# A change to a kernel

A Trainium2 kernel in raw Bass. Each change is traced through the code before it is run; then its result is given, and at the end why.

## The inputs

From the reference program:

~~~python
D_MODEL = 1024
BATCH = 1
SEQ = 128
DEPTH = 2
DEC_BATCH = 1
DEC_SEQ = 128
PAST_LEN = 128
GRID_W = 64
ROPE_BASE = 10000.0
HEAD_DIM = 64
A_HEADS = 6
A_KV_HEADS = 2
A_GROUP = A_HEADS // A_KV_HEADS
WINDOW = 128
WBLK = 128
B_HEADS = 4
NA_KH = 8
NA_KW = 16
C_HEADS = 6
C_Q_RANK = 256
C_KV_RANK = 128
C_NOPE = 64
C_ROPE = 32
C_V = 64
MIX_W = (A_HEADS + B_HEADS + C_HEADS) * HEAD_DIM
IN_WIDTHS = (A_HEADS * HEAD_DIM, A_KV_HEADS * HEAD_DIM, A_KV_HEADS * HEAD_DIM,
             B_HEADS * HEAD_DIM, B_HEADS * HEAD_DIM, B_HEADS * HEAD_DIM,
             C_Q_RANK, C_KV_RANK, C_ROPE)
IN_COLS = sum(IN_WIDTHS)
HEAD_SCALE = HEAD_DIM ** -0.5
C_SCALE = (C_NOPE + C_ROPE) ** -0.5
QBLK = 128
N_EXPERTS = 64
TOP_K = 6
MOE_GROUPS = 8
MOE_TOPK_GROUPS = 4
D_EXPERT = 256
D_SHARED = 256
ROUTED_SCALE = 2.5
MOE_BLK = 128
NEG = -1e30
EPS = 1e-6
kernel_name = "hybrid_dit_prefix_step"
~~~

The reference program's inputs, by name, type and shape:

~~~text
x_prompt: float32 [1, 128, 1024]
x_sample: float32 [1, 128, 1024]
cache_a_k: float32 [1, 2, 128, 2, 64]
cache_a_v: float32 [1, 2, 128, 2, 64]
cache_b_k: float32 [1, 2, 128, 4, 64]
cache_b_v: float32 [1, 2, 128, 4, 64]
cache_c_kv: float32 [1, 2, 128, 128]
cache_c_krope: float32 [1, 2, 128, 32]
c: float32 [1, 1024]
c_ctx: float32 [1024]
norm1_g: float32 [2, 1024]
norm2_g: float32 [2, 1024]
w_ada: float32 [2, 1024, 6144]
b_ada: float32 [2, 6144]
w_in: float32 [2, 1024, 1824]
a_sink: float32 [2, 6]
b_rpb: float32 [2, 4, 15, 31]
c_q_norm_g: float32 [2, 256]
c_w_uq: float32 [2, 256, 576]
c_kv_norm_g: float32 [2, 128]
c_w_ukv: float32 [2, 128, 768]
w_out: float32 [2, 1024, 1024]
router_w: float32 [2, 1024, 64]
router_bias: float32 [2, 64]
exp_w_gate: float32 [2, 64, 1024, 256]
exp_w_up: float32 [2, 64, 1024, 256]
exp_w_down: float32 [2, 64, 256, 1024]
sh_w_gate: float32 [2, 1024, 256]
sh_w_up: float32 [2, 1024, 256]
sh_w_down: float32 [2, 256, 1024]
final_norm_g: float32 [1024]
~~~

## The kernel

This version passes the check below. Parts that the changes do not touch are left out, as marked.

~~~python
from contextlib import ExitStack
import numpy as np
import concourse.bass as bass
from concourse import mybir
F32 = mybir.dt.float32
BF16 = mybir.dt.bfloat16
I32 = mybir.dt.int32
ALU = mybir.AluOpType
ACT = mybir.ActivationFunctionType
AX = mybir.AxisListType
P = 128
DEPTH, D, T = 2, 1024, 128
# ... lines 13 to 25 left out
GRID_W, NA_KH, NA_KW = 64, 8, 16
# ... lines 27 to 73 left out
C_ROT64, C_ROT32, C_MASK, C_ID, C_UP = 0, 64, 96, 224, 352
C_CUM, C_TIE, C_SLOT, C_PART, C_EVEN, C_KEY, C_CAP, C_OVER, C_PLACE, C_COLS = 480, 608, 672, 800, 801, 817, 818, 882, 886, 950
def constants():
    t = np.arange(T)
    row, col = (t // GRID_W).astype(np.float32), (t % GRID_W).astype(np.float32)
    k = np.zeros((P, C_COLS), np.float32)
    for at, dim in ((C_ROT64, HD), (C_ROT32, CR)):
        n = dim // 4
        inv = (np.float32(10000.0) ** (-np.arange(n, dtype=np.float32) / np.float32(n))).astype(np.float32)
        ang = np.concatenate([row[:, None] * inv, col[:, None] * inv], axis=-1).astype(np.float32)
# ... lines 84 to 89 left out
    k[:, C_ID:C_ID + P] = np.eye(P)
    k[:, C_UP:C_UP + P] = np.triu(np.ones((P, P)), 1)
    k[:E, C_CUM:C_CUM + E] = np.triu(np.ones((E, E)))
    k[:E, C_CUM + E:C_CUM + 2 * E] = np.triu(np.ones((E, E)), 1)
    k[:, C_TIE:C_TIE + 64] = np.tril(np.ones((GROUPS, GROUPS)), -1).reshape(1, 64)
# ... lines 95 to 106 left out
def backbone(nc, I, consts, skew, rows, O):
    y_prompt, y_sample, new_ak, new_av, new_bk, new_bv, new_ckv, new_kr = O
    ctx = ExitStack()
    with ctx:
# ... lines 111 to 135 left out
        tbl = sb("tbl", [P, C_COLS])
        ones = sb("ones", [P, P])
# ... lines 138 to 228 left out
        sht = moe_view([2, NG * T])
        shift_rows = kt_buf[:, KEYT * KH * T - NG * D:]
        x1g = kt_buf[:, 0:KD * NG * T].rearrange("p (c n) -> p c n", c=KD)
        last_gains = heads[:, 0:D]
        root = rdiag
        row16, row2 = rdiag[0:16, 0, :], rdiag[0:2, 1, :]
        by_expert = ada_sb[0:E, 0:4 * T]
        beyond = rdiag[:].rearrange("p g n -> p (g n)")[0:E, 0:2 * T]
        ps = ctx.enter_context(nc.psum_tensor("ps", [P, 8, 512], F32))
        ident = tbl[:, C_ID:C_ID + P]
        xview = ps[:, 0:4, :].rearrange("p b (c n) -> p (b c) n", c=2)
        cache_ak, cache_av = cache[:, 0:128], cache[:, 128:256]
        cache_bk, cache_bv = cache[:, 256:512], cache[:, 512:768]
        cache_ckv, cache_kr = cache[:, 768:896], cache[:, 896:928]
        ADA_K = ((0, 3), (3, 6), (6, 8))
        ada_late = [[(0, 1), (0, 2), (1, 0)], [(1, 1), (1, 2)]]
        ada_first = [0, len(ada_late[0])]
        ada_at = [[(-1, 0, 1), (2, 3, 4)], [(-1, 1, 3)]]
        WIN_K = ((0, 2), (2, 4), (4, 6), (6, 7), (7, 8))
        NWIN = len(WIN_K)
        SPLIT_K = ((0, 6), (6, 8))
        opening = [("split", 0, 0), ("split", 0, 1), ("in", 0), ("in", 1), ("split", 1, 0), ("split", 1, 1),
                   ("in", 2), ("in", 3), ("in", 4)]
        opening_at = {("split", 0, 0): 0, ("split", 0, 1): SLOT, ("in", 0): SLOT + 2048, ("in", 1): 3 * SLOT,
                      ("split", 1, 0): 2 * SLOT, ("split", 1, 1): 3 * SLOT + 2 * IN_COLS,
                      ("in", 2): 0, ("in", 3): 2 * IN_COLS, ("in", 4): SLOT}
        opened = [("opening", q) for q in range(NSLOT + 2)]
        tail = [("out", 0), ("out", 1)]
        entries = [(opened if l == 0 else [("in", i) for i in range(NWIN)])
                   + [("ada", *a, i) for a in ada_late[l] for i in range(3)] + tail for l in range(DEPTH)]
        first, behind = [0], []
        for es in entries:
            behind.append(first[-1] + len(es))
            first.append(behind[-1] + NSLOT - 1)
        slots = [{e: (first[l] + i) % NSLOT for i, e in enumerate(es)} for l, es in enumerate(entries)]
        s_const = sem("s_const")
        s_x = sem("s_x")
        s_vec, s_more_vec = sem("s_vec"), sem("s_more_vec")
        s_small = sem("s_small")
        s_skew, s_bias = sem("s_skew"), sem("s_bias")
        s_rows, s_shift = sem("s_rows"), sem("s_shift")
        s_ring = [sem(f"s_ring{q}") for q in range(NSLOT)]
        s_chunk = [sem(f"s_chunk{c}") for c in range(NCH + ONCE)]
        s_open = {ent: s_chunk[j] for j, ent in enumerate(opening)}
# ... lines 273 to 276 left out
        s_set = sem("s_set")
        s_dve, s_act = sem("s_dve"), sem("s_act")
        names = ("xt_t", "xt_c", "vec_t", "cols_c", "ctanh", "csilu", "half_mm", "half_d", "half_t", "first_sq", "ada_mm", "ada_c", "ada_t", "ada_add", "win_mm", "mod", "sq", "ssq", "ms", "zl_mm", "rs", "rdiag", "rs_mm",
                 "hn", "ht_d", "ht_a", "z_mm", "z_d", "z_a", "stat_d", "stat_a", "stat_r", "lat_d", "kcq_t",
# ... lines 281 to 287 left out
        S = {n: sem("s_" + n) for n in names}
# ... lines 289 to 302 left out
            return chunk(c).rearrange("p (k f) -> p k f", k=KD)
        def down_of(c):
            return chunk(c).rearrange("p (k d) -> p k d", k=2)
        sh_gate_up = heads[:].rearrange("p (g k f) -> p g k f", g=2, k=KD)
        sh_down = wide[:]
        def ring_count(l, ent):
            q = slots[l][ent]
            upto = [e for m in range(l) for e in entries[m] if slots[m][e] == q and e[0] != "opening"]
            upto += [e for e in entries[l][:entries[l].index(ent) + 1] if slots[l][e] == q and e[0] != "opening"]
            return 16 * len(upto)
        def load_of(part, i, e):
            return LOADS.index((part, i, e))
        def landed(l, n):
            c = chunk_of(l, n)
            upto = [LOADS[j] for m in range(l) for j in range(len(LOADS)) if chunk_of(m, j) == c]
            upto += [LOADS[j] for j in range(n + 1) if chunk_of(l, j) == c]
            return 16 * (sum(i >= 0 for part, i, e in upto) + sum(loads_of(ent) for j, ent in enumerate(opening) if j == c))
        def rows_of(l, i):
            at = opening_at["in", i] if l == 0 else slots[l]["in", i] * SLOT
# ... lines 322 to 328 stand in the diff
        def ada_count(ent):
            return [e for es in entries for e in es if e[0] == "ada"].index(ent) + 1
        score_groups = [(0, i, 4) for i in range(0, NH, 4)] + [(1, i, 2) for i in (0, 4, 2, 6, 8, 12, 10, 14)]
        NSG = len(score_groups)
        NPAIR = NSG // 2
        S_BANK, P_BANK = (0, 1, 2, 5), (3, 6)
        Y_BANK = (2, 6, 4, 5)
        def heads_of(n):
            t, h0, nh = score_groups[n]
            return TURN[h0:h0 + nh]
        def has_sink(n):
            return any(h < A_H for h in heads_of(n))
        def value_of(h, key_tile):
            if h < A_H:
                o = HD * (h // A_GROUP)
                return cache_av[:, o:o + HD] if key_tile == 2 else z[:, key_tile, O_VA + o:O_VA + o + HD]
            if h < A_H + B_H:
                o = HD * (h - A_H)
                return cache_bv[:, o:o + HD] if key_tile == 2 else z[:, key_tile, O_VB + o:O_VB + o + HD]
# ... lines 348 to 369 left out
        def copy_set(eng, n, on_act):
# ... lines 371 to 373 left out
            if kind == "kr":
                dst = kt[CN:CD, :, 1 + B_H // 2:, :]
                src = ps[CN:CD, bank, 0:KEYT * T].rearrange("p (i n) -> p i n", i=KEYT).unsqueeze(2)\
                    .to_broadcast([CR, KEYT, C_H, T])
            elif kind == "k":
# ... lines 379 to 385 left out
                src = ps[0:d, bank, 0:m * NG * T].rearrange("p (s t n) -> p s t n", s=m, t=NG)
            if on_act:
                eng.activation(dst, src, ACT.Copy, scale=scale).then_inc(S["qk_a"], 1)
            else:
                eng.tensor_scalar(dst, src, scale, None, ALU.mult).then_inc(S["qk_d"], 1)
        @block.sync
        def _(sp):
            sp.dma_start(wide[:, 0, :], I["x_prompt"][0]).then_inc(s_x, 16)
            sp.dma_start(wide[:, 1, :], I["x_sample"][0]).then_inc(s_x, 16)
            for ent in opening:
                if ent == ("in", 2):
                    sp.wait_ge(S["half_mm"], 1)
                if ent == ("in", 4):
                    sp.wait_ge(S["half_mm"], 2)
                if ent[0] == "split":
                    _, h, part = ent
                    k0, k1 = SPLIT_K[part]
                    for s in range(2):
                        o = s * D + h * 512
                        sp.dma_start(split_of(h, part)[:, :, s, :], I["w_ada"][0, k0 * P:k1 * P, o:o + 512]
# ... lines 406 to 411 stand in the diff
            for l in range(DEPTH):
                w_in, w_out = I["w_in"][l], I["w_out"][l]
                es = entries[l]
                for i, ent in enumerate(es):
                    if ent[0] == "opening":
                        continue
                    q = slots[l][ent]
                    dst = ring[:, q, :]
                    if i < NSLOT and l:
                        had = [LOADS[j] for j in range(len(LOADS) - NCH, len(LOADS))
                               if chunk_of(l - 1, j) < RCH and chunk_of(l - 1, j) // (SLOT // CHUNK) == q]
                        for part, signal in (("gate", "gl"), ("up", "gu"), ("down", "y1")):
                            steps = [step for p_, step, e in had if p_ == part]
                            if steps:
                                sp.wait_ge(S[signal], done - (STEPS - 1 - max(steps)))
                    if i >= NSLOT:
                        before = es[i - NSLOT]
                        if before[0] == "ada":
                            sp.wait_ge(S["ada_mm"], ada_count(before))
                        elif before[0] == "in":
                            sp.wait_ge(S["win_mm"], NWIN * l + before[1] + 1)
                        elif before == ("opening", 2):
                            sp.wait_ge(S["half_mm"], 3)
                        elif before == ("opening", 3):
                            sp.wait_ge(S["half_mm"], 4)
# ... lines 437 to 439 left out
                    if ent[0] == "ada":
                        _, al, third, part = ent
                        k0, k1 = ADA_K[part]
                        sp.dma_start(dst[:, 0:(k1 - k0) * 2048].rearrange("p (k n) -> p k n", k=k1 - k0),
                                     I["w_ada"][al, k0 * P:k1 * P, third * 2048:(third + 1) * 2048]
                                     .rearrange("(k p) n -> p k n", p=P)).then_inc(s_ring[q], 16)
                    elif ent[0] == "in":
                        k0, k1 = WIN_K[ent[1]]
                        sp.dma_start(rows_of(l, ent[1]), w_in[k0 * P:k1 * P, :].rearrange("(k p) n -> p k n", p=P)
                                     ).then_inc(s_ring[q], 16)
                    elif ent[0] == "out":
                        k0 = 4 * ent[1]
# ... lines 452 to 456 left out
                def load(part, e, c, there):
                    sp.dma_start(chunk(c),
                                 I["exp_w_" + part][l, e, :, :].rearrange("(p k) n -> p (k n)", p=P)
                                 ).then_inc(there, 16)
                def load_half(e, c, h, there):
                    sp.dma_start(down_of(c)[:, :, h * 512:(h + 1) * 512],
                                 I["exp_w_down"][l, e, :, h * 512:(h + 1) * 512].rearrange("(p k) n -> p k n", p=P)
                                 ).then_inc(there, 16)
                for n in range(RCH):
# ... lines 466 to 470 left out
                    if n == 6:
                        sp.wait_ge(S["pv"], NPAIR * (l + 1))
                        for g, name in enumerate(("sh_w_gate", "sh_w_up")):
                            sp.dma_start(sh_gate_up[:, g], I[name][l].rearrange("(k p) f -> p k f", p=P)
# ... lines 475 to 485 left out
                for i, (kind, u) in enumerate(ORDER):
                    if i == LOOP:
                        sp.wait_ge(S["more"], l + 1)
                        again = sp.value_load(xpairs[0:1, 0:1], min_val=1, max_val=XP_MAX)
                        with sp.Fori(0, again) as x:
                            e = [sp.value_load(xexp[0:1, bass.ds(2 * x + (AGAIN + q), 1)], min_val=0, max_val=E - 1)
                                 for q in range(2)]
                            for part in PARTS:
                                for part_b, step_b, _ in (last_use(load_of(part, -1, 0)), last_use(load_of(part, -1, 1))):
# ... lines 495 to 501 left out
                    if n > load_of("gate", i, 0):
                        continue
                    if i == DOWN_LOAD:
                        sp.wait_ge(S["gl"], steps_done(LOADS[NCH + 1][1]))
                        settle()
                        sp.dma_start(sh_down, I["sh_w_down"][l].rearrange("(k p) d -> p k d", p=P)).then_inc(s_shared, 16)
                    ids = []
                    waited = None
                    for part in PARTS:
                        halved = part == "down" and i == STEPS - 1
                        for e in range(FEW[kind]):
                            if n + e >= NCH + ONCE:
                                part_b, step_b, _ = last_use(n + e)
# ... lines 515 to 538 left out
        def _(pool):
            def small_loads(l):
                for dst, src in ((w_router[:], I["router_w"][l].rearrange("(k p) n -> p k n", p=P)),
                                 (rbias[:], I["router_bias"][l:l + 1, :].to_broadcast([P, E])),
                                 (kvg[:], I["c_kv_norm_g"][l:l + 1, :].to_broadcast([P, CKV])),
                                 (sink[:, 0:8].rearrange("p (j a) -> p j a", j=2)[:, :, 0:A_GROUP],
                                  I["a_sink"][l:l + 1, :].rearrange("o (j a) -> o j a", j=2)
                                  .to_broadcast([P, 2, A_GROUP]))):
                    pool.dma_start(dst, src).then_inc(s_small, 16)
            def attention_loads(l):
                for dst, src in ((w_uq, I["c_w_uq"][l].rearrange("(k p) n -> p k n", p=P)),
                                 (w_ukv, I["c_w_ukv"][l]),
                                 (cache_ak, I["cache_a_k"][0, l].rearrange("t h d -> t (h d)")),
                                 (cache_av, I["cache_a_v"][0, l].rearrange("t h d -> t (h d)")),
                                 (cache_bk, I["cache_b_k"][0, l].rearrange("t h d -> t (h d)")),
                                 (cache_bv, I["cache_b_v"][0, l].rearrange("t h d -> t (h d)")),
                                 (cache_ckv, I["cache_c_kv"][0, l]),
                                 (cache_kr, I["cache_c_krope"][0, l])):
                    pool.dma_start(dst, src).then_inc(s_small, 16)
            def bias_table(l):
                for h in range(B_H):
                    for r in range(3):
# ... lines 561 to 563 left out
                        src = I["b_rpb"][l, h, rr:rr + 1, :].to_broadcast([GRID_W, RPB_C])
                        pool.dma_start(out, src).then_inc(s_skew, 16)
            pool.memset(ones[:], 1.0).then_inc(s_set, 1)
            pool.memset(mhalf[:], -0.5).then_inc(s_set, 1)
            pool.memset(csilu[:], 0.0).then_inc(s_set, 1)
            pool.memset(sink[:], NEG).then_inc(s_set, 1)
            pool.memset(xg[:], 0.0).then_inc(s_set, 1)
            pool.memset(vec_rows[V_C:V_B, 1, :], 0.0).then_inc(s_set, 1)
            pool.wait_ge(s_set, 6)
            pool.dma_start(vec_rows[V_N2:V_QG, 0, :], I["norm2_g"][0].rearrange("(r p) -> r p", p=P)).then_inc(s_more_vec, 16)
            pool.dma_start(vec_rows[V_B:V_N1, 1, :], I["b_ada"][1].rearrange("(r p) -> r p", p=P)).then_inc(s_more_vec, 16)
            pool.dma_start(vec_rows[V_N1:V_N2, 1, :], I["norm1_g"][1].rearrange("(r p) -> r p", p=P)).then_inc(s_more_vec, 16)
            pool.dma_start(vec_rows[V_N2:V_QG, 1, :], I["norm2_g"][1].rearrange("(r p) -> r p", p=P)).then_inc(s_more_vec, 16)
            for l in range(DEPTH):
                pool.dma_start(vec_rows[V_QG:V_ROWS, l, :], I["c_q_norm_g"][l].rearrange("(r p) -> r p", p=P))\
# ... lines 579 to 582 left out
            for l in range(DEPTH):
                pool.wait_ge(S["ms"], 2 * l + 1)
                pool.tensor_tensor(rs[:], ms[:], mhalf[:, 0:NG], ALU.pow).then_inc(S["rs"], 1)
                if l == 0:
                    pool.wait_ge(S["half_mm"], 4)
# ... lines 588 to 607 left out
                    pool.dma_start(out[0, l].rearrange("t h d -> t (h d)"), z[:, 0, o:o + w]).then_inc(s_out, 16)
                pool.dma_start(new_kr[0, l], z[:, 0, O_KR:IN_COLS]).then_inc(s_out, 16)
                pool.wait_ge(S["lat_d"], l + 1)
                pool.dma_start(new_ckv[0, l], z[:, 0, O_CKV:O_KR]).then_inc(s_out, 16)
                pool.wait_ge(S["row_c"], l + 1)
                pool.dma_start(rows[0:1, :].rearrange("o (r n) -> (o r) n", r=16), row16).then_inc(s_rows, 16)
                pool.wait_ge(s_rows, 16 * (l + 1))
                pool.wait_ge(S["p_t"], NSG * (l + 1))
                pool.dma_start(shift_rows, rows[0:1, :].to_broadcast([P, NG * D])).then_inc(s_shift, 16)
                pool.wait_ge(S["ms"], 2 * l + 2)
                pool.tensor_tensor(rs[:], ms[:], mhalf[:, 0:NG], ALU.pow).then_inc(S["rs"], 1)
                if l + 1 < DEPTH:
                    pool.wait_ge(S["key"], l + 1)
                    small_loads(l + 1)
                    bias_table(l + 1)
            pool.wait_ge(S["sh_a"], 2 * DEPTH)
            pool.dma_start(last_gains, I["final_norm_g"].rearrange("(o n) -> o n", o=1).to_broadcast([P, D]))\
                .then_inc(s_more_vec, 16)
            pool.wait_ge(S["ms"], 2 * DEPTH + 1)
# ... lines 627 to 632 stand in the diff
            pe.wait_ge(s_x, 32)
            for h in range(2):
                for c in range(4 * h, 4 * h + 4):
                    for t in range(NG):
                        last = pe.transpose(xview[:, c, t * T:(t + 1) * T], wide[:, t, c * P:(c + 1) * P], ident)
                last.then_inc(S["xt_t"], 1)
            pe.wait_ge(s_vec, 16 * 2)
            pe.wait_ge(s_more_vec, 16 * 6)
            for l in range(DEPTH):
                last = pe.transpose(ps[:, 4, l * P:l * P + V_ROWS], vec_rows[:, l, :], ident[0:V_ROWS, 0:V_ROWS])
            last.then_inc(S["vec_t"], 1)
            def sq_before(n):
                return (0, 0, KD, KD + 4)[n - 1]
            def sum_squares(n, i, b):
                pe.wait_ge(S["sq"], sq_before(n) + i + 1)
                for k in (2 * i, 2 * i + 1):
                    last = squares_of(k, b)
                if i == 3:
                    last.then_inc(S["ssq"], 1)
            def squares_of(k, b):
                for g in range(NG):
                    o = (k % 4) * 256 + g * T
                    last = pe.matmul(ps[:, b, 2 * g:2 * g + 2], wide[:, k // 4, o:o + T], ones[:, 0:2],
                                     start=(k == 0 and g == 0), stop=(k == KD - 1), skip_group_check=True)
                return last
            def spread(n, b):
                pe.wait_ge(S["rdiag"], n)
                pe.matmul(ps[:, b, 256:512], ones[:], rdiag[:].rearrange("p g n -> p (g n)"),
                          start=True, stop=True).then_inc(S["rs_mm"], 1)
            def ada_part(l, third, part):
                ent = ("ada", *third, part)
# ... lines 664 to 666 left out
                pe.wait_ge(s_ring[slots[l][ent]], ring_count(l, ent))
                for k in range(*ADA_K[part]):
                    for q in range(4):
                        o = (k - ADA_K[part][0]) * 2048 + q * 512
                        last = pe.matmul(ps[32 * q:32 * q + 32, 7, :], csilu[:, k, :], ring[:, slots[l][ent], o:o + 512],
                                         start=(k == 0), stop=(k == KD - 1))
                last.then_inc(S["ada_mm"], 1)
            def ada_turn(n):
                pe.wait_ge(S["ada_c"], n + 1)
                for j in range(4):
                    last = pe.transpose(ps[:, 7, j * P:(j + 1) * P], ada_sb[:, j * P:(j + 1) * P], ident)
                last.then_inc(S["ada_t"], 1)
            def split_part(h, part):
                pe.wait_ge(s_open["split", h, part], 32)
                w = split_of(h, part)
                for k in range(*SPLIT_K[part]):
                    for q in range(4):
                        last = pe.matmul(ps[32 * q:32 * q + 32, 7, h * 256:(h + 1) * 256], csilu[:, k, :],
                                         w[:, k - SPLIT_K[part][0], q // 2, (q % 2) * 256:(q % 2 + 1) * 256],
                                         start=(k == 0), stop=(k == KD - 1))
                last.then_inc(S["half_mm"], 1)
            def split_turn(h):
                pe.wait_ge(S["half_d"], 2 * h + 1)
                for j in (2 * h, 2 * h + 1):
                    last = pe.transpose(ps[:, 6, j * P:(j + 1) * P], ada_sb[:, j * P:(j + 1) * P], ident)
                last.then_inc(S["half_t"], 1)
            def in_product(l, i, k, t, n):
# ... lines 694 to 725 stand in the diff
            done = xdone = 0
            done = xdone = 0
            for l in range(DEPTH):
                if l:
                    for i in range(4):
                        sum_squares(2 * l + 1, i, 5)
                    spread(2 * l + 1, 5)
                    pe.wait_ge(S["ht_d"], 2 * l + 1)
                for i in range(NWIN):
                    if l == 0 and i < 2:
                        continue
                    if l == 0:
                        pe.wait_ge(s_open["in", i], 16)
                    else:
                        pe.wait_ge(s_ring[slots[l]["in", i]], ring_count(l, ("in", i)))
                    for k in range(*WIN_K[i]):
                        if k == 1:
                            pe.wait_ge(S["ht_d"], 2 * l + 2)
# ... lines 744 to 747 left out
                        for t, n in order:
                            if (k, t, n) == (0, 1, 0):
                                pe.wait_ge(S["hn"], 2 * l + 1)
                            last = in_product(l, i, k, t, n)
                            if k == KD - 1:
                                if (t, n) == (1, 3):
                                    last.then_inc(S["zl_mm"], 1)
                                elif n == 2:
# ... lines 756 to 761 left out
                for t in range(NG):
                    for c in range(2):
                        last = pe.transpose(ps[:, 0, (2 * c + t) * T:(2 * c + t + 1) * T],
                                            z[:, t, O_CQ + c * P:O_CQ + (c + 1) * P], ident)
                last.then_inc(S["kcq_t"], 1)
                pe.wait_ge(s_small, 16 * 12 * (l + 1))
                for i in range(KEYT):
                    src = cache_ckv if i == 2 else z[:, i, O_CKV:O_KR]
                    last = pe.transpose(ps[:, 1, i * T:(i + 1) * T], src, ident)
# ... lines 771 to 795 left out
                def head_set(n):
# ... lines 797 to 800 left out
                    elif n % 2 == 0:
# ... lines 802 to 804 left out
                    if kind == "kr":
                        for i in range(KEYT):
                            src = cache[:, 768 + CKV - CN:928] if i == 2 else z[:, i, O_KR - CN:IN_COLS]
                            last = pe.transpose(ps[0:CD, bank, i * T:(i + 1) * T], src, ident)
                    elif kind == "k":
                        for s in range(1 + B_H // 2):
                            last = pe.transpose(ps[:, bank, s * T:(s + 1) * T], key_pair(s, i), ident)
                    elif kind == "q":
                        for a in range(i, min(i + 2, PAIRS)):
                            for t in range(NG):
                                o = ((a - i) * NG + t) * T
                                last = pe.transpose(ps[:, bank, o:o + T], pair_of(a, t), ident)
                    else:
                        for h in range(i, i + 2):
                            for t in range(NG):
                                o = ((h - i) * NG + t) * T
                                last = pe.transpose(ps[0:CD, bank, o:o + T], qc[:, t, h, :], ident)
# ... lines 822 to 847 left out
                def probs_by_key(n):
                    pe.wait_ge(S["norm"], NSG * l + n + 1)
                    for j in range(4):
                        last = pe.transpose(ps[:, P_BANK[n % 2], j * T:(j + 1) * T], pr[:, n % 2, j * T:(j + 1) * T], ident)
# ... lines 852 to 868 left out
                def shift_row():
                    pe.transpose(ps[0:16, 6, 0:P], modl[:, l, 24:24 + KD, :].rearrange("p c g -> p (c g)"), ident)
# ... lines 871 to 889 left out
                pe.matmul(ps[:, 6, 2 * P:3 * P], ones[0:2, :], row2, start=True, stop=True).then_inc(S["shr_mm"], 1)
# ... lines 891 to 937 left out
                for t in range(NG):
                    for c in range(KD):
                        pe.matmul(ps[:, 2 + 2 * t + c // 4, (c % 4) * P:(c % 4 + 1) * P], x1g[:, c, t * T:(t + 1) * T],
                                  ident, start=(c % 4 == 0), stop=False, is_transpose=True, skip_group_check=True)
# ... lines 942 to 950 left out
                pe.matmul(ps[:, 6, 0:E], tbl[:, C_UP:C_UP + P], mask[:, 0, :], start=True, stop=True)
                pe.matmul(ps[:, 6, E:2 * E], tbl[:, C_UP:C_UP + P], mask[:, 1, :], start=True, stop=False)
                pe.matmul(ps[:, 6, E:2 * E], ones[:], mask[:, 0, :], start=False, stop=True)\
                    .then_inc(S["pos_mm"], 1)
                for i in range(NG):
                    last = pe.matmul(ps[0:E, 7, 0:2], mask[:, i, :], ones[:, 0:2], start=(i == 0), stop=(i == 1))
                last.then_inc(S["cnt_mm"], 1)
                def order_experts():
                    pe.wait_ge(S["key"], l + 1)
                    pe.matmul(ps[0:E, 7, 64:128], ones[0:E, 0:E], kdiag[:], start=True, stop=True)\
                        .then_inc(S["key_mm"], 1)
                def list_experts():
                    pe.wait_ge(S["ohr"], l + 1)
                    pe.matmul(ps[0:1, 7, 128:128 + E], tbl[0:E, C_PART:C_PART + 1], ohr[:], start=True, stop=True)\
                        .then_inc(S["xid_mm"], 1)
                def slots_by_expert():
                    for i in range(4):
                        src = (pos1 if i < 2 else we)[:, i % 2, :]
                        last = pe.transpose(ps[0:E, 6, i * T:(i + 1) * T], src, ident)
# ... lines 970 to 983 left out
                def shared_by_feature():
                    for c in range(2):
                        last = pe.transpose(ps[:, 7, c * T:(c + 1) * T], act_[:, 1, c * P:(c + 1) * P], ident)
# ... lines 987 to 993 left out
                def count_units():
                    pe.wait_ge(S["nb"], l + 1)
                    pe.matmul(ps[0:XU, 7, 128:128 + 2 * E], nbb[:, 0:XU], tbl[0:E, C_CUM:C_CUM + 2 * E],
                              start=True, stop=True).then_inc(S["cum_mm"], 1)
                def units_by_expert():
                    pe.wait_ge(S["inr"], l + 1)
                    pe.transpose(ps[0:E, 7, 0:XU], inr[:], ident[0:XU, 0:XU]).then_inc(S["one_t"], 1)
                    pe.matmul(ps[:, 7, 64:64 + 2 * XU], ones[0:XU, :], diag[:], start=True, stop=True)\
# ... lines 1002 to 1019 left out
                def step(J, G, kind, i, extra=None, end=False):
# ... lines 1021 to 1038 left out
                    for part, signal, b in (("gate", "gl", 6), ("up", "gu", 7)):
                        if end and b == 7:
                            for _ in range(WARM_LAST):
                                pe.matmul(ps[:, 7, :], ident, tbl[:, 0:512], start=True, stop=True)
# ... lines 1043 to 1074 left out
                    for t in range(NG):
                        pe.transpose(ps[:, 7, t * T:(t + 1) * T], pickw[:, t, :], ident)
                    for c in range(2):
                        last = pe.transpose(ps[:, 7, 256 + c * P:256 + (c + 1) * P], act_[:, 0, c:DE:2], ident)
# ... lines 1079 to 1088 left out
                    for b in range(2):
# ... lines 1090 to 1108 left out
                        if b == 0 and i == SHARED[0] - 1:
                            spread(2 * l + 2, 7)
# ... lines 1111 to 1134 left out
                for _ in gather(done + (LOOP + l + 1)):
                    pass
                for i in range(LOOP, STEPS):
                    step(done + i, done + (i + l + 1), ORDER[i][0], i, end=(i == STEPS - 1))
                done = done + STEPS
            for i in range(4):
                pe.wait_ge(S["x2"], 4 * (DEPTH - 1) + i + 1)
                for t in range(NG):
                    for c in (2 * i, 2 * i + 1):
                        last = pe.transpose(ps[:, 4 + 2 * t + c // 4, (c % 4) * P:(c % 4 + 1) * P],
                                            xt[:, c, t * T:(t + 1) * T], ident)
                last.then_inc(S["x2_t"], 1)
        @block.scalar
        def _(act):
            own = [0]
            def then(ins):
                own[0] += 1
                ins.then_inc(s_act, 1)
                act.wait_ge(s_act, own[0])
            def squares(stream, at):
                for i in range(4):
                    act.wait_ge(stream, at + i + 1)
# ... lines 1157 to 1163 stand in the diff
            act.dma_start(vec_rows[V_N1:V_N2, 0, :], I["norm1_g"][0].rearrange("(r p) -> r p", p=P)).then_inc(s_vec, 16)
            act.wait_ge(S["vec_t"], 1)
            act.activation(ctanh[:].rearrange("p a b -> p (a b)"), ps[:, 6, 0:V_B], ACT.Tanh,
                           scale=0.5).then_inc(S["ctanh"], 1)
            act.wait_ge(s_x, 32)
            for t in range(NG):
                act.activation(ht[:].rearrange("p a b -> p (a b)")[:, t * D:(t + 1) * D], wide[:, t, :], ACT.Square,
# ... lines 1171 to 1176 stand in the diff
                if l:
                    squares(S["x2"], 4 * (l - 1))
                act.wait_ge(S["hn"], 2 * l + 1)
                act.wait_ge(S["mod"], 2 * l + 1)
                for c in range(4, KD):
                    for g in range(NG):
                        last = act.activation(ht[:, c, g * T:(g + 1) * T], ht[:, c, g * T:(g + 1) * T], ACT.Identity,
                                              scale=gs1[:, c, g:g + 1], bias=mod[:, c, g:g + 1])
                last.then_inc(S["ht_a"], 1)
                act.wait_ge(S["zl_mm"], l + 1)
                for t in range(NG):
                    act.activation(wide[:, t, 0:CQ], ps[:, 4 * t + 3, O_CQ - 3 * NZ:O_CKV - 3 * NZ], ACT.Square,
                                   accum_out=st[:, t:t + 1])
                    last = act.activation(wide[:, t, CQ:CQ + CKV], ps[:, 4 * t + 3, O_CKV - 3 * NZ:O_KR - 3 * NZ],
                                          ACT.Square, accum_out=st[:, 2 + t:3 + t])
                last.then_inc(S["stat_a"], 1)
                for t in range(NG):
                    act.wait_ge(S["z_mm"] if t == 0 else S["win_mm"], l + 1 if t == 0 else NWIN * (l + 1))
                    act.activation(z[:, t, NZ:2 * NZ], ps[:, 4 * t + 1, 0:NZ], ACT.Copy).then_inc(S["z_a"], 1)
# ... lines 1196 to 1230 left out
                for n in range(NSG):
                    if n + 1 < NSG:
                        probs(n + 1)
                    if n == 0:
                        act.wait_ge(S["row_t"], l + 1)
                        act.activation(row16, ps[0:16, 6, 0:P], ACT.Copy)
                        for g in range(NG):
                            last = act.activation(row2[:, g * E:(g + 1) * E], ps[0:NG, 6, P:P + E], ACT.Copy,
                                                  scale=ident[0:NG, g:g + 1])
# ... lines 1240 to 1249 left out
                for t in range(NG):
                    act.activation(root[:, t, :], ident, ACT.Copy, scale=root_c[:, t:t + 1]).then_inc(S["root"], 1)
# ... lines 1252 to 1310 left out
        def _(dve):
# ... lines 1312 to 1320 left out
            def diagonals(n):
                dve.wait_ge(S["rs"], n)
                for g in range(NG):
                    last = dve.tensor_scalar(rdiag[:, g, :], ident, rs[:, g:g + 1], None, ALU.mult)
# ... lines 1325 to 1331 left out
            def normed(c0, c1, b):
                rsb = ps[:, b, 256:512].unsqueeze(1).to_broadcast([P, c1 - c0, NG * T])
                return dve.tensor_tensor(ht[:, c0:c1, :], xt[:, c0:c1, :], rsb, ALU.mult)
            dve.wait_ge(S["ctanh"], 1)
            dve.wait_ge(s_set, 5)
# ... lines 1337 to 1344 left out
            dve.tensor_copy(xt[:, 0:4, :], xview[:, 0:4, :]).then_inc(S["xt_c"], 1)
# ... lines 1346 to 1350 left out
            dve.wait_ge(S["xt_c"], 2)
            normed(0, 4, 5)
            normed(4, KD, 5).then_inc(S["hn"], 1)
            def split_modulation(h):
                dve.wait_ge(S["half_mm"], 2 * h + 2)
                dve.tensor_copy(ada_sb[:, h * 256:(h + 1) * 256], ps[:, 7, h * 256:(h + 1) * 256]).then_inc(S["half_d"], 1)
                dve.wait_ge(S["half_t"], h + 1)
                for s in range(2):
                    lo = KD * s + 4 * h
                    last = dve.tensor_tensor(modl[:, 0, lo:lo + 4, :].rearrange("p (q j) g -> p j q g", q=2),
# ... lines 1361 to 1363 left out
                                             .unsqueeze(3).to_broadcast([P, 2, 2, NG]), ALU.add)
                last.then_inc(S["half_d"], 1)
                dve.wait_ge(S["half_d"], 2 * h + 2)
                c = slice(4 * h, 4 * h + 4)
                return dve.scalar_tensor_tensor(gs1[:, c, :], modl[:, 0, KD + 4 * h:KD + 4 * h + 4, :], 1.0,
                                                colsl[:, 0, V_N1 + 4 * h:V_N1 + 4 * h + 4].unsqueeze(2)
                                                .to_broadcast([P, 4, NG]), ALU.add, ALU.mult)
            dve.wait_ge(S["cols_c"], 1)
            dve.wait_ge(S["hn"], 1)
# ... lines 1373 to 1379 left out
            def ada_add(n):
# ... lines 1381 to 1383 left out
                dve.tensor_tensor(modl[:, al, lo:lo + 16, :].rearrange("p (q j) g -> p j q g", q=4),
                                  ps[:, 7, :].rearrange("p (j q r) -> p j q r", j=4, q=4)[:, :, :, 0:NG],
                                  colsl[:, al, V_B + lo:V_B + lo + 16].rearrange("p (q j) -> p j q", q=4).unsqueeze(3)
                                  .to_broadcast([P, 4, 4, NG]), ALU.add).then_inc(S["ada_add"], 1)
            def gains(l, gs, at, gain):
                dve.scalar_tensor_tensor(gs[:], modl[:, l, at:at + KD, :], 1.0,
                                         colsl[:, l, gain:gain + KD].unsqueeze(2).to_broadcast([P, KD, NG]),
# ... lines 1391 to 1393 left out
            for l in range(DEPTH):
                mod, cols = modl[:, l], colsl[:, l]
                if l:
# ... lines 1397 to 1403 left out
                    normed(4, KD, 5).then_inc(S["hn"], 1)
                    dve.wait_ge(S["hn"], 2 * l + 1)
# ... lines 1406 to 1411 left out
                def move_z(t, n):
                    if n == 0:
                        dve.tensor_copy(z[:, t, 0:O_KA].rearrange("p (a j d) -> p a j d", j=A_KV, d=HD),
                                        ps[:, 4 * t, 0:O_KA].rearrange("p (j a d) -> p a j d", j=A_KV, d=HD))
                    lo = O_KA if n == 0 else n * NZ
                    dve.tensor_copy(z[:, t, lo:(n + 1) * NZ], ps[:, 4 * t + n, lo - n * NZ:NZ]).then_inc(S["z_d"], 1)
                dve.wait_ge(S["z_mm"], l + 1)
                move_z(0, 0)
                dve.wait_ge(S["stat_r"], l + 1)
                for t in range(NG):
                    dve.tensor_scalar(z[:, t, O_CQ:O_CKV], ps[:, 4 * t + 3, O_CQ - 3 * NZ:O_CKV - 3 * NZ],
                                      rst[:, t:t + 1], None, ALU.mult)
                    last = dve.scalar_tensor_tensor(z[:, t, O_CKV:O_KR],
                                                    ps[:, 4 * t + 3, O_CKV - 3 * NZ:O_KR - 3 * NZ],
                                                    rst[:, 2 + t:3 + t], kvg[:], ALU.mult, ALU.mult)
                last.then_inc(S["lat_d"], 1)
                move_z(0, 2)
                dve.wait_ge(S["win_mm"], NWIN * (l + 1))
# ... lines 1430 to 1436 stand in the diff
                dve.wait_ge(S["z_a"], 4 * l + 4)
                def rotate(x, at, width, heads, signal=None):
                    cos = tbl[:, at:at + width].unsqueeze(1).to_broadcast([P, heads, width])
                    sin = tbl[:, at + width:at + 2 * width].unsqueeze(1).to_broadcast([P, heads, width])
                    tmp = [rtmp[:, i, 0:heads * width].rearrange("p (h w) -> p h w", h=heads) for i in range(4)]
                    dve.tensor_tensor(tmp[0], x[:, :, 0, :], cos, ALU.mult)
                    dve.tensor_tensor(tmp[1], x[:, :, 1, :], sin, ALU.mult)
                    dve.tensor_tensor(tmp[2], x[:, :, 1, :], cos, ALU.mult)
                    then(dve.tensor_tensor(tmp[3], x[:, :, 0, :], sin, ALU.mult))
                    dve.tensor_tensor(x[:, :, 0, :], tmp[0], tmp[1], ALU.subtract)
                    last = dve.tensor_tensor(x[:, :, 1, :], tmp[2], tmp[3], ALU.add)
                    if signal is None:
                        then(last)
                    else:
                        last.then_inc(signal, 1)
                rotate(z[:, 1, 0:O_VA].rearrange("p (h s w) -> p h s w", s=2, w=32), C_ROT64, 32, A_H + A_KV)
                rotate(z[:, 1, O_KR:IN_COLS].rearrange("p (h s w) -> p h s w", s=2, w=16), C_ROT32, 16, 1,
                       S["rope"])
# ... lines 1455 to 1493 left out
                def normalise(n):
# ... lines 1495 to 1501 left out
                    dve.tensor_tensor(p, p, rden[:, at].unsqueeze(2).to_broadcast([P, nh, 512 // nh]), ALU.mult)\
# ... lines 1503 to 1562 left out
                then(dve.tensor_tensor(selv[:], score[:], rbias[:].unsqueeze(1).to_broadcast([P, NG, E]), ALU.add))
# ... lines 1564 to 1577 left out
                then(dve.tensor_tensor(selv[:].rearrange(by_group, g=GROUPS), selv[:].rearrange(by_group, g=GROUPS),
                                       barred[:].rearrange("p t g -> p (t g)").unsqueeze(2)
                                       .to_broadcast([P, NG * GROUPS, PER]), ALU.add))
# ... lines 1581 to 1604 left out
                def choose(kind, u):
                    few, w = FEW[kind], SLOTS[kind]
                    at = posu[:, :, bass.ds(u, few)] if not isinstance(u, int) else posu[:, :, u:u + few]
                    dve.tensor_tensor(pick[:].rearrange("p t (e s) -> p t e s", e=few),
                                      tbl[:, C_SLOT:C_SLOT + w].unsqueeze(1).unsqueeze(1)
                                      .to_broadcast([P, NG, few, w]),
                                      at.unsqueeze(3).to_broadcast([P, NG, few, w]), ALU.is_equal)\
                        .then_inc(S["sel"], 1)
                def weigh(kind, u, G):
# ... lines 1614 to 1616 left out
                    dve.tensor_tensor(pickw[:].rearrange("p t (e s) -> p t e s", e=few),
                                      pick[:].rearrange("p t (e s) -> p t e s", e=few),
                                      at.unsqueeze(3).to_broadcast([P, NG, few, w]), ALU.mult).then_inc(S["sw"], 1)
# ... lines 1620 to 1627 left out
                then(dve.tensor_scalar(key[:, 0:1], ps[0:E, 7, 0:1], float(E), tbl[0:E, C_KEY:C_KEY + 1],
                                       ALU.mult, ALU.add))
                dve.tensor_scalar(kdiag[:], ident[0:E, 0:E], key[:, 0:1], None, ALU.mult).then_inc(S["key"], 1)
# ... lines 1631 to 1635 left out
                dve.tensor_scalar(ohr[:], tbl[0:E, C_PLACE:C_PLACE + E], place[:, 1:2], None, ALU.is_equal)\
# ... lines 1637 to 1645 left out
                then(dve.tensor_tensor(cmpk[:], ohr[:], tbl[0:E, C_CAP:C_CAP + E], ALU.mult))
                then(dve.tensor_reduce(cap_e[:, 0:1], cmpk[:], AX.X, ALU.add))
                then(dve.tensor_tensor(cap_e[:, 1:2], key[:, 2:3], cap_e[:, 0:1], ALU.subtract))
                then(dve.tensor_scalar(cnt[:], tbl[0:E, C_OVER:C_OVER + 4], cap_e[:, 1:2], None, ALU.is_lt))
                then(dve.tensor_reduce(key[:, 1:2], cnt[:], AX.X, ALU.add))
                dve.tensor_scalar(nbb[:], ones[0:E, :], key[:, 1:2], None, ALU.mult).then_inc(S["nb"], 1)
# ... lines 1652 to 1662 left out
                def count_units():
                    dve.wait_ge(S["cum_mm"], l + 1)
                    then(dve.tensor_copy(cum[:], ps[0:XU, 7, 128:128 + 2 * E]))
                    number = tbl[0:XU, C_PART:C_PART + 1]
# ... lines 1667 to 1675 left out
                    dve.tensor_scalar(diag[:, 0:XU], ident[0:XU, 0:XU], uv[:, 2:3], None, ALU.mult)
                    dve.tensor_scalar(diag[:, XU:2 * XU], ident[0:XU, 0:XU], uv[:, 3:4], None, ALU.mult)\
                        .then_inc(S["inr"], 1)
                def units_by_expert():
                    then(dve.tensor_scalar(fin[0:1, 0:16], tbl[0:1, C_EVEN:C_EVEN + 16], cum[0:1, E - 1:E], None,
# ... lines 1681 to 1696 left out
                def step(J, G, i, kind=None, u=None):
# ... lines 1698 to 1724 left out
                    if i == SHARED[0] - 1:
                        dve.wait_ge(S["rs_mm"], 2 * l + 2)
                        normed(0, 4, 7)
                        normed(4, KD, 7).then_inc(S["hn"], 1)
                        dve.wait_ge(S["hn"], 2 * l + 2)
# ... lines 1730 to 1775 left out
_INS = ["x_prompt", "x_sample", "cache_a_k", "cache_a_v", "cache_b_k", "cache_b_v", "cache_c_kv", "cache_c_krope",
        "c", "c_ctx", "norm1_g", "norm2_g", "w_ada", "b_ada", "w_in", "a_sink", "b_rpb", "c_q_norm_g", "c_w_uq",
# ... lines 1778 to 1781 left out
def kernel(**inputs):
# ... lines 1783 to 1790 left out
    arrays["consts"] = constants()
    consts = nc.dram_tensor("consts", (P, C_COLS), F32, kind="ExternalInput").ap()
# ... lines 1793 to 1795 left out
    backbone(nc, aps, consts, skew, rows, outs)
    r = run_bass_kernel_spmd(nc, [arrays], core_ids=[0])
    return tuple(r.results[0][f"out_{i}"] for i in range(len(_OUTS)))
~~~

## The check

Each version is built for the chip and then run in the instruction-level simulator with its race detector on. The run must end, and the outputs must be finite and agree with the reference within bounds. A version can fail by a data race, a semaphore race, a deadlock, NaN or inf, wrong values, a read of memory that it has not written, or a refusal by the build. The simulator fills memory that was never written with NaN and refuses most reads of bytes that still belong to an earlier tile.

## Change 1, to the kernel above

~~~diff
--- before.py
+++ after.py
@@ -322,7 +322,7 @@
             n = WIN_K[i][1] - WIN_K[i][0]
             return ring_buf[:, at:at + n * IN_COLS].rearrange("p (k n) -> p k n", k=n)
         def loads_of(ent):
-            return 2 if ent[0] == "split" else 1
+            return 2 if ent[0] == "split" or ent == ("in", 0) else 1
         def split_of(h, part):
             at, (k0, k1) = opening_at["split", h, part], SPLIT_K[part]
             return ring_buf[:, at:at + (k1 - k0) * 1024].rearrange("p (k s n) -> p k s n", k=k1 - k0, s=2)
@@ -406,6 +406,10 @@
                                      .rearrange("(k p) n -> p k n", p=P)).then_inc(s_open[ent], 16)
                 else:
                     k0, k1 = WIN_K[ent[1]]
+                    if ent[1] == 0:
+                        sp.dma_start(rows_of(0, 0)[:, 0, :], I["w_in"][0][0:P, :]).then_inc(s_open[ent], 16)
+                        sp.dma_start(rows_of(0, 0)[:, 1, :], I["w_in"][0][P:2 * P, :]).then_inc(s_open[ent], 16)
+                        continue
                     sp.dma_start(rows_of(0, ent[1]), I["w_in"][0][k0 * P:k1 * P, :].rearrange("(k p) n -> p k n", p=P)
                                  ).then_inc(s_open[ent], 16)
             done = 0
@@ -627,6 +631,12 @@
             pool.tensor_tensor(rs[:], ms[:], mhalf[:, 0:NG], ALU.pow).then_inc(S["rs"], 1)
         @block.tensor
         def _(pe):
+            def unread(n, b):
+                for _ in range(n):
+                    pe.matmul(ps[:, b, :].rearrange("p (i n) -> p i n", i=4), ones[:],
+                              ones[:].unsqueeze(1).to_broadcast([P, 4, P]), start=True, stop=True)
+            pe.wait_ge(s_set, 1)
+            unread(3, 7)
             pe.wait_ge(s_const, 48)
             pe.wait_ge(s_set, 6)
             pe.transpose(ps[:, 6, 0:V_B], vec_rows[0:V_B, 0, :], ident[0:V_B, 0:V_B]).then_inc(S["vec_t"], 1)
@@ -694,32 +704,39 @@
                 o = n * NZ
                 return pe.matmul(ps[:, 4 * t + n, 0:NZ], ht[:, k, t * T:(t + 1) * T],
                                  rows_of(l, i)[:, k - WIN_K[i][0], o:o + NZ], start=(k == 0), stop=(k == KD - 1))
+            unread(1, 7)
+            spread(1, 5)
+            unread(3, 7)
             pe.wait_ge(S["csilu"], 1)
             split_part(0, 0)
-            spread(1, 5)
             split_part(0, 1)
+            pe.wait_ge(S["xt_c"], 2)
+            unread(1, 3)
             split_turn(0)
+            unread(1, 3)
             pe.wait_ge(S["ht_d"], 1)
             for i in range(2):
                 pe.wait_ge(s_open["in", i], 16)
                 for k in range(*WIN_K[i]):
                     if k == 1:
+                        pe.wait_ge(s_open["in", 0], 32)
                         pe.wait_ge(S["ht_d"], 2)
                     for n in range(4):
                         in_product(0, i, k, 0, n)
+            pe.wait_ge(S["hn"], 1)
+            for k in range(4):
+                in_product(0, k // 2, k, 1, 0)
+            in_product(0, 0, 0, 1, 1)
             split_part(1, 0)
             split_part(1, 1)
-            pe.wait_ge(S["hn"], 1)
-            in_product(0, 0, 0, 1, 0)
-            in_product(0, 0, 1, 1, 0)
+            in_product(0, 0, 1, 1, 1)
             split_turn(1)
-            for n in range(4):
-                if n == 2:
-                    pe.wait_ge(S["half_d"], 4)
+            in_product(0, 1, 2, 1, 1)
+            in_product(0, 1, 3, 1, 1)
+            pe.wait_ge(S["half_d"], 4)
+            for n in (2, 3):
                 for i in range(2):
                     for k in range(*WIN_K[i]):
-                        if n == 0 and i == 0:
-                            continue
                         last = in_product(0, i, k, 1, n)
                     if n == 3:
                         last.then_inc(S["win_mm"], 1)
@@ -1157,7 +1174,7 @@
                     act.activation(wide[:].rearrange("p a b -> p (a b)")[:, i * 512:(i + 1) * 512],
                                    xt[:].rearrange("p a b -> p (a b)")[:, i * 512:(i + 1) * 512],
                                    ACT.Square).then_inc(S["sq"], 1)
-            act.dma_start(tbl[:], consts).then_inc(s_const, 16)
+            act.dma_start(ident, consts[:, C_ID:C_ID + P]).then_inc(s_const, 16)
             act.dma_start(vec_rows[V_C:V_C + KD, 0, :], I["c_ctx"].rearrange("(r p) -> r p", p=P)).then_inc(s_const, 16)
             act.dma_start(vec_rows[V_C + KD:V_B, 0, :], I["c"][0].rearrange("(r p) -> r p", p=P)).then_inc(s_const, 16)
             act.dma_start(vec_rows[V_B:V_N1, 0, :], I["b_ada"][0].rearrange("(r p) -> r p", p=P)).then_inc(s_vec, 16)
@@ -1171,6 +1188,9 @@
                                accum_out=st[:, t:t + 1]).then_inc(S["first_sq"], 1)
             act.wait_ge(S["xt_t"], 2)
             act.activation(xt[:, 4:8, :], xview[:, 4:8, :], ACT.Copy).then_inc(S["xt_c"], 1)
+            act.wait_ge(S["half_mm"], 3)
+            act.dma_start(tbl[:, 0:C_ID], consts[:, 0:C_ID]).then_inc(s_const, 16)
+            act.dma_start(tbl[:, C_ID + P:], consts[:, C_ID + P:]).then_inc(s_const, 16)
             done = xdone = 0
             for l in range(DEPTH):
                 mod = modl[:, l]
@@ -1430,7 +1450,7 @@
                 move_z(1, 0)
                 move_z(1, 2)
                 dve.wait_ge(s_bias, 64 * (l + 1))
-                dve.wait_ge(s_const, 48)
+                dve.wait_ge(s_const, 80)
                 dve.tensor_tensor(bias_b, bias_b,
                                   tbl[:, C_MASK:C_MASK + T].unsqueeze(1).to_broadcast([P, B_H, T]), ALU.add)
                 dve.wait_ge(S["z_d"], 4 * l + 4)
~~~

### Trace

1. The diff, hunk by hunk.
   - `loads_of`: returns 2 for `("in", 0)`, which feeds `landed`.
   - sync: `("in", 0)` becomes two DMAs, into `rows_of(0, 0)[:, 0, :]` and `[:, 1, :]`. Each adds 16 to `s_open["in", 0]`.
   - tensor, start: `unread(n, b)` is added. After `s_set` ≥ 1, three of its matmuls go into bank 7.
   - tensor, opening: `spread(1, 5)` moves up. `unread` is issued into banks 7 and 3, the latter behind `xt_c` ≥ 2. A wait `s_open["in", 0]` ≥ 32 is added at `k == 1`, and the t = 1 products are reordered over banks 4 to 7.
   - scalar: the first `tbl` load shrinks to `ident`. After `half_mm` ≥ 3 the two remaining column ranges are loaded, each adding 16 to `s_const`.
   - vector: the `s_const` wait goes from 48 to 80.

2. Counts for `loads_of`. `opening.index(("in", 0))` is 2, so the semaphore is `s_chunk[2]`. It receives 16 + 16 = 32 in the opening. `landed` adds `loads_of(ent)` for j == c, so later waits on chunk 2 start from 32. The printed arithmetic agrees with the new issue count.

3. Shapes of the two loads. `WIN_K[0]` is (0, 2), so `rows_of(0, 0)` is [P, 2, IN_COLS]. Rows 0..127 of `w_in[0]` go to index 0 and rows 128..255 to index 1. The bytes are those the former `(k p) n -> p k n` load filled. The `continue` skips only the former single load.

4. Do the waits on `s_open["in", 0]` mean what they claim? Sync issues, back to back and with no wait between them:
   - `sp.dma_start(rows_of(0, 0)[:, 0, :], ...).then_inc(s_open[ent], 16)`
   - `sp.dma_start(rows_of(0, 0)[:, 1, :], ...).then_inc(s_open[ent], 16)`

   Both are therefore in flight together on one semaphore. The tensor engine runs i = 0: `pe.wait_ge(s_open["in", i], 16)`, then for k = 0 the four products n = 0..3, reading `[:, 0, o:o + NZ]`. At k = 1 comes `pe.wait_ge(s_open["in", 0], 32)`.

   The value 16 is intended to mean that the first DMA has landed. The Trainium skill's page on DMA says that a transfer runs on up to 16 engines which finish independently, each posting +1, and that with two DMAs in flight on one semaphore the wait for the first multiple of 16 can pass before the first has landed. For example, 12 increments from the first DMA plus 4 from the second make 16, while four engines' shares of k-tile 0 are still missing.

5. Could queue order on sync rescue the wait at 16? The same page states that completion is not FIFO per issuing engine and that DMAs through the same engine are not ordered. Nothing in the code makes sync wait for the first before issuing the second. The wait at 32 is sound, being the total, but it comes after the k = 0 products have been issued. The split loads, which also put two DMAs on one semaphore, are awaited only at `32` in `split_part`. They have no intermediate wait. The new ≥ 16 wait is thus satisfiable by different increments, on every schedule, by construction.

   For i = 1 the wait is on `s_open["in", 1]`, still one load of 16, and is sound.

6. `s_const`. Three initial DMAs give 48, and the tensor engine waits for exactly 48. The two later ones follow `act.wait_ge(S["half_mm"], 3)`. The third `half_mm` increment is in `split_part(1, 0)`, after the tensor engine passed its wait at 48. Vector waits for 80, the full total. Here the intermediate value is isolated by an ordering chain. `C_ID` + P = 352 closes the two ranges around `ident` without overlap, and the printed mask and rotation reads follow the wait at 80.

7. `unread` operands. `ones` is written by the first pool memset, which carries the first `s_set` increment. The output is 4 × 128 = 512 fp32, one bank. No printed line uses bank 7 before `split_part(0, 0)`, whose k = 0 matmuls start with `start=True` on the same engine. For bank 3, `xview` spans banks 0..3 and its copies out are the vector and scalar ones that make `xt_c` 2; the wait precedes both bank 3 uses. `in_product(0, 0, 0, 0, 3)` then starts afresh.

8. Does moving `spread(1, 5)` deadlock? It waits on `rdiag` ≥ 1, which rests on `rs`, `ms` and the first squares. The printed part of that chain needs no split matmul. Some vector lines of the chain are left out. The result in bank 5, columns 256..511, is read by `normed(..., 5)`.

9. Bank 5 is next written by `in_product(0, 0, 0, 1, 1)`. It stands after `pe.wait_ge(S["hn"], 1)`, raised by the second `normed`, so the reads are over. Bank 4, n = 0, is likewise after that wait.

10. Coverage of t = 1: n = 0 gets k = 0..3 and n = 1 gets k = 0, 1, 2, 3. The loop `for n in (2, 3)` gives n = 2 and 3 all four k, with `win_mm` raised at n = 3 for i = 0 and 1. Banks 6 and 7 are written only behind `half_d` ≥ 4, so `split_turn` and the vector reads there are finished. Every sum is complete and has one `start`.

11. The one unclosed place is step 4. The certain fault is the wait at 16 on a semaphore that two unordered DMAs raise together. The unsafe read of `rows_of(0, 0)[:, 0, :]` is its consequence, and could be reported as a data race or unwritten read instead. The cause itself is a wait that different increments can meet, and it is met first, before any product is used. The forecast is a semaphore race at the first ("in", 0) wait.

Verdict before the run: it fails with a semaphore race (chance of passing: 7 in 100).

### Result

The version failed with a semaphore race.

~~~text
SemaphoreRace: PE (I-2876) waits for semaphore $115 s_chunk2 >= 16, which can be met by SP (I-58) (incremented it to 16) and also by SP (I-59) (incremented it to 32): on hardware the wait may pass after either.
~~~

## Trying a fix

Step 4 found this: I-58 and I-59 are the two ("in", 0) loads on s_chunk2, and PE I-2876 is the wait at 16. Each half needs its own count. `s_ring[0]`, idle during the opening, can carry the second without another semaphore.

~~~diff
--- before.py
+++ after.py
@@ -310,5 +310,5 @@
             upto = [e for m in range(l) for e in entries[m] if slots[m][e] == q and e[0] != "opening"]
             upto += [e for e in entries[l][:entries[l].index(ent) + 1] if slots[l][e] == q and e[0] != "opening"]
-            return 16 * len(upto)
+            return 16 * (len(upto) + (q == 0))
         def load_of(part, i, e):
             return LOADS.index((part, i, e))
@@ -323,5 +323,5 @@
             return ring_buf[:, at:at + n * IN_COLS].rearrange("p (k n) -> p k n", k=n)
         def loads_of(ent):
-            return 2 if ent[0] == "split" or ent == ("in", 0) else 1
+            return 2 if ent[0] == "split" else 1
         def split_of(h, part):
             at, (k0, k1) = opening_at["split", h, part], SPLIT_K[part]
@@ -409,5 +409,5 @@
                     if ent[1] == 0:
                         sp.dma_start(rows_of(0, 0)[:, 0, :], I["w_in"][0][0:P, :]).then_inc(s_open[ent], 16)
-                        sp.dma_start(rows_of(0, 0)[:, 1, :], I["w_in"][0][P:2 * P, :]).then_inc(s_open[ent], 16)
+                        sp.dma_start(rows_of(0, 0)[:, 1, :], I["w_in"][0][P:2 * P, :]).then_inc(s_ring[0], 16)
                         continue
                     sp.dma_start(rows_of(0, ent[1]), I["w_in"][0][k0 * P:k1 * P, :].rearrange("(k p) n -> p k n", p=P)
@@ -720,5 +720,5 @@
                 for k in range(*WIN_K[i]):
                     if k == 1:
-                        pe.wait_ge(s_open["in", 0], 32)
+                        pe.wait_ge(s_ring[0], 16)
                         pe.wait_ge(S["ht_d"], 2)
                     for n in range(4):
~~~

Each wait at 16 now counts one load. The first ordinary ring load follows sync's wait for `half_mm` ≥ 3, which the tensor engine raises after its wait on `s_ring[0]`, so no later increment competes. `ring_count` adds 16 for slot 0, and `loads_of` returns to one load on chunk 2. The risk is a left-out ring wait that does not use `ring_count`, or an ordering fault in the moved products that the semaphore race hid. A pass is likely. Chance of passing: 83 in 100.

The patched version passed the check.

The patch cures the fault: the simulator's run ended without a race, so the named risk of a left-out ring wait outside `ring_count` did not show; the patched version was not run on a chip. The split load and the early k = 0 products remain, with no wait added. The cost is that `ring_count` carries an offset for slot 0. A semaphore of the second half's own would also serve. The halves do not strictly need separate counts: one wait at 32 before the k = 0 products would be free of this race too, at the loss of their early start (not run). The moved products passed only with the rest.

## Why change 1 failed

The rule comes from the message and the Trainium skill's DMA page: engines post their increments independently, so one DMA's early increments can fill another's count, and an issuing engine's DMAs do not complete in FIFO order. The later wait for the total comes after the four k = 0 products have been issued.

In the passing kernel a single DMA filled `("in", 0)`, so 16 was its whole count.

A run on a chip could give wrong values (not run): the k = 0 products could read rows that have not landed, the kind of stale read the skill page records on trn2.

The trace in hindsight. Step 4 decided it. Step 5 rightly refused queue order as a rescue and cleared the split loads, which are awaited only at 32. Its words "The new ≥ 16 wait" are false: the diff shows that wait as an unchanged line, and the new wait is the one at 32. What changed is that a second DMA came to raise the semaphore.

Step 10 is false in "Every sum is complete": the opening gives each t = 1 sum only k = 0..3 of eight. k = 4..7 follow in the `for i in range(NWIN)` loop, and `stop` falls at `KD - 1`.

The result settles step 11's doubt about a data race or unwritten-read report. Step 8 rested partly on left-out vector lines. The patched version keeps that early `spread(1, 5)` and passes.

To carry over. When one load is split into two DMAs so that a consumer can start on the first half, check, for any wait below the total, that every increment it does not count is on another semaphore, or is ordered after the wait or after the increments that it counts. Step 6 shows the ordered case: `s_const` is awaited at 48, and the later loads on it follow that wait.
